# A change to a kernel

A Trainium2 kernel in Tile. Each change is traced through the code before it is run; then its result is given, and at the end why.

## The inputs

From the reference program:

~~~python
D_MODEL = 2048
BATCH = 1
SEQ = 128
DEPTH = 1
DEC_BATCH = 1
DEC_SEQ = 512
PAST_LEN = 128
GRID_W = 64
N_HEADS = 8
QK_NOPE_DIM = 128
ROPE_DIM = 64
V_DIM = 128
KV_RANK = 256
ATTN_W = N_HEADS * V_DIM
CONV_W = D_MODEL - ATTN_W
CONV_K = 3
Q_COLS = N_HEADS * (QK_NOPE_DIM + ROPE_DIM)
IN_COLS = Q_COLS + KV_RANK + ROPE_DIM + 3 * CONV_W
D_FF = -(-8 * D_MODEL // (3 * 256)) * 256
Q_BLOCK = 128
ROPE_THETA = 10000.0
EPS = 1e-6
kernel_name = "hybrid_mla_shortconv_diffusion_step"
_drawn_inputs = setup_inputs
def setup_inputs(seed: int = 0) -> dict:
    key = jax.random.key(seed)
    ks = jax.random.split(key, 24)
    f32 = jnp.float32
    def nrm(k, shape, s=1.0):
        return jax.random.normal(k, shape, f32) * s
    def gain(k, shape):
        return 1.0 + 0.05 * jax.random.normal(k, shape, f32)
    return {
        'x_prompt': nrm(ks[0], (BATCH, SEQ, D_MODEL)),
        'x_sample': nrm(ks[1], (DEC_BATCH, DEC_SEQ, D_MODEL)),
        'cache_ckv': nrm(ks[2], (DEC_BATCH, DEPTH, PAST_LEN, KV_RANK)),
        'cache_krope': nrm(ks[3], (DEC_BATCH, DEPTH, PAST_LEN, ROPE_DIM)),
        'c': nrm(ks[4], (DEC_BATCH, D_MODEL)),
        'c_ctx': nrm(ks[5], (D_MODEL,)),
        'w_ada': nrm(ks[6], (DEPTH, D_MODEL, 6 * D_MODEL), 0.5 * D_MODEL ** -0.5),
        'b_ada': nrm(ks[7], (DEPTH, 6 * D_MODEL), 0.02),
        'g_norm1': gain(ks[8], (DEPTH, D_MODEL)),
        'w_in': nrm(ks[9], (DEPTH, D_MODEL, IN_COLS), D_MODEL ** -0.5),
        'g_kv': gain(ks[10], (DEPTH, KV_RANK)),
        'w_uk': nrm(ks[11], (DEPTH, KV_RANK, N_HEADS, QK_NOPE_DIM), KV_RANK ** -0.5),
        'w_uv': nrm(ks[12], (DEPTH, KV_RANK, N_HEADS, V_DIM), KV_RANK ** -0.5),
        'w_conv': nrm(ks[13], (DEPTH, CONV_K, CONV_W), CONV_K ** -0.5),
        'g_attn_out': gain(ks[14], (DEPTH, ATTN_W)),
        'g_conv_out': gain(ks[15], (DEPTH, CONV_W)),
        'w_out': nrm(ks[16], (DEPTH, D_MODEL, D_MODEL), D_MODEL ** -0.5),
        'g_norm2': gain(ks[17], (DEPTH, D_MODEL)),
        'w_gate_up': nrm(ks[18], (DEPTH, D_MODEL, 2 * D_FF), D_MODEL ** -0.5),
        'w_down': nrm(ks[19], (DEPTH, D_FF, D_MODEL), D_FF ** -0.5),
        'g_final': gain(ks[20], (D_MODEL,)),
    }
def setup_inputs(seed=0):
    import zlib
    import numpy as np
    out = dict(_drawn_inputs(seed))
    spreads = {}
    factors = {'cache_krope': 3.351, 'g_attn_out': 5.654, 'g_conv_out': 5.62, 'g_norm2': 4.099}
    for name, (base, spread) in spreads.items():
        noise = np.random.default_rng([zlib.crc32(name.encode()), seed]).standard_normal(out[name].shape)
        drawn = base * np.exp(spread * noise) if base else spread * noise
        out[name] = __import__('jax').numpy.asarray(drawn.astype(out[name].dtype))
    for name, factor in factors.items():
        out[name] = (out[name] * factor).astype(out[name].dtype)
    return out
~~~

## The kernel

This version passes the check below.

~~~python
from contextlib import ExitStack
import numpy as np
import concourse.bacc as bacc
import concourse.bass as bass
import concourse.tile as tile
from concourse import mybir
from concourse.bass_utils import run_bass_kernel_spmd
F32 = mybir.dt.float32
F32R = mybir.dt.float32r
AF = mybir.ActivationFunctionType
ALU = mybir.AluOpType
AX = mybir.AxisListType
P = 128
D = 2048
KT = D // P
NH = 8
NOPE = 128
ROPE = 64
KVR = 256
CW = 1024
DFF = 5632
NMID = DFF // P
CHUNK = 4
NCH = NMID // CHUNK
S = 512
C = 128
QK = NOPE + ROPE
SCALE = QK ** -0.5
EPS = 1e-6
GRID_W = 64
NR, NT = 54, 6
NEARLY = 8
GROUPS = [[0]] + [[k, k + 1] for k in range(1, 15, 2)] + [[15]]
RATES = (1.25, 0.0, 1.0, 0.6, 1.6)
LAG = 1
_OFF = {}
_n = 0
for _name, _w in (("bada", 2 * 96), ("g1", 2 * KT), ("g2", 2 * KT), ("gkv", 2),
                  ("gattn", 8), ("gconv", 8), ("gfin", KT), ("wconv", 24), ("ident", P),
                  ("ctx", 2 * P), ("ctxkr", P), ("sel", 4)):
    _OFF[_name] = (_n, _n + _w)
    _n += _w
NCONST = _n
def build(nc, a):
    with tile.TileContext(nc, schedule_with_timeline_sim=True) as tc, ExitStack() as es:
        pool = es.enter_context(tc.tile_pool(name="sb", bufs=1))
        psum = es.enter_context(tc.tile_pool(name="ps", bufs=1, space=bass.MemoryType.PSUM))
        _emit(nc, tc, pool, psum, a)
class _Halves:
    def __init__(self, t0, t1):
        self.t = (t0, t1)
    def __getitem__(self, key):
        return self.t[key[1]][key[0], key[2]]
def _emit(nc, tc, pool, psum, a):
    V, A, T, G = nc.vector, nc.scalar, nc.tensor, nc.gpsimd
    def R(dtype=F32, shape=(P, 2, 320), name="r"):
        return pool.tile(list(shape), dtype, name=name, tag="R", bufs=NR)
    def T1(dtype=F32, shape=(P, 2, 320), name="t1"):
        return pool.tile(list(shape), dtype, name=name, tag="T1", bufs=NT)
    def T2(dtype=F32, shape=(P, 2, 320), name="t2"):
        return pool.tile(list(shape), dtype, name=name, tag="T2", bufs=NT)
    def tagged(tag, shape, bufs, dtype=F32):
        return pool.tile(list(shape), dtype, name=tag, tag=tag, bufs=bufs)
    def small(shape, name, bufs=2):
        return tagged(name, shape, bufs)
    def psA():
        return psum.tile([P, 2, 512], F32, name="psA", tag="psA", bufs=2)
    def psB():
        return psum.tile([P, 512], F32, name="psB", tag="psB", bufs=4)
    def sam(t):
        return t[:, :, 0:256]
    def pro(t):
        return t[:, :, 256:320]
    def row(t):
        return t[:, :, 0:320]
    def two(ap, n):
        return ap.rearrange("p (j n) -> p j n", j=2)
    PARTS = ((0, sam), (1, pro))
    def last_of(engine):
        return next(i for i in reversed(nc.cur_bb.bb.instructions) if i.engine == engine.engine)
    class after:
        def __init__(self, *ins):
            self.c = [tc.issue_after(i) for i in ins]
        def __enter__(self):
            for c in self.c:
                c.__enter__()
        def __exit__(self, *e):
            for c in self.c:
                c.__exit__(*e)
    def split(hi, lo, src):
        A.copy(hi, src)
        return V.tensor_tensor(lo, src, hi.bitcast(F32), op=ALU.subtract)
    def split_mul(hi, lo, src, s):
        A.mul(hi, src, s)
        V.scalar_tensor_tensor(lo, src, s, hi.bitcast(F32), op0=ALU.mult, op1=ALU.subtract)
    def load(src, shape):
        raw = tagged("wr", shape, 3)
        nc.sync.dma_start(raw, src)
        return raw
    def wsplit(raw):
        hi, lo = tagged("wh", raw.shape, 4, F32R), tagged("wl", raw.shape, 4, F32R)
        newest[V] = split(hi, lo, raw).ins
        background()
        return hi, lo
    def mm3(out, w, x, first, last, n=320, halves=(0, 1)):
        for i, (p, q) in enumerate(((0, 0), (0, 1), (1, 0))):
            for j in halves:
                newest[T] = T.matmul(out[:, j, 0:n], w[p], x[q][:, j, 0:n], start=first and i == 0, stop=last and i == 2).ins
    def fetch(dst, src):
        with after(newest[nc.sync]):
            newest[nc.sync] = nc.sync.dma_start(dst, src).ins
    newest = {}
    cc = pool.tile([P, KT, 2], F32, name="cc")
    newest[nc.sync] = nc.sync.dma_start(cc, a["cc"]).ins
    const = pool.tile([P, NCONST], F32, name="const")
    def cst(name, *dims):
        lo, hi = _OFF[name]
        ap = const[:, lo:hi]
        if len(dims) == 2:
            ap = ap.rearrange("p (a b) -> p a b", a=dims[0])
        return ap
    ident = cst("ident")
    bada = cst("bada", 96, 2)
    ones = pool.tile([P, P], F32, name="ones")
    G.memset(ones, 1.0)
    eps = pool.tile([P, 1], F32, name="eps")
    G.memset(eps, EPS)
    sc = pool.tile([P, KT, 2], F32, name="sc")
    scp = R(F32, (P, KT, 32))
    G.memset(scp, 0.0)
    A.activation(sc, cc, AF.Silu)
    A.copy(scp[:, :, 0:2], sc)
    mod1 = pool.tile([P, KT, 2, 2], F32, name="mod1")
    mod2 = pool.tile([P, 64, 2], F32, name="mod2")
    def rstd(ssq, width, halves=(0, 1), out=None, wide=False):
        out = out or R()
        v, t = T2(), T1()
        pa = psA() if wide else None
        ps = {j: pa[:, j, 0:320] if wide else psB()[:, 0:320] for j in halves}
        for j in halves:
            T.matmul(ps[j], ones, ssq[:, j, :], start=True, stop=True)
        for j in halves:
            A.activation(t[:, j, :], ps[j], AF.Ln, bias=eps, scale=1.0 / width)
            V.tensor_scalar(v[:, j, :], ps[j], 1.0 / width, EPS, op0=ALU.mult, op1=ALU.add)
        hs = slice(halves[0], halves[-1] + 1)
        vv, tt, oo = v[:, hs, :], t[:, hs, :], out[:, hs, :]
        A.activation(oo, tt, AF.Exp, scale=-0.5)
        V.tensor_tensor(tt, oo, oo, op=ALU.mult)
        V.scalar_tensor_tensor(tt, tt, -0.5, vv, op0=ALU.mult, op1=ALU.mult)
        V.scalar_tensor_tensor(oo, tt, 1.5, oo, op0=ALU.add, op1=ALU.mult)
        return out
    def add_sq(acc, t, first, e=G):
        if first:
            A.activation(acc, t, AF.Square)
        else:
            q = T2()
            qv = q if len(t.shape) == 3 else q[:, 0, :]
            A.activation(qv, t, AF.Square)
            e.tensor_tensor(acc, acc, qv, op=ALU.add)
    def ada1(g):
        pb = psB()
        for q in range(4):
            if q % 2:
                ws = [T2(F32, (P, 2, 256)) for _ in range(2)]
                for i in range(2):
                    fetch(ws[i], a["ada1"][g, q, :, 2 * i:2 * i + 2])
            else:
                w = tagged("wr", (P, 4, 256), 3)
                fetch(w, a["ada1"][g, q])
                ws = [w[:, 0:2], w[:, 2:4]]
            for i in range(2):
                for j in range(4):
                    T.matmul(pb[32 * j:32 * j + 32, 0:P], scp[:, 4 * q + 2 * i + j // 2, :],
                             ws[i][:, j // 2, (j % 2) * P:(j % 2 + 1) * P], start=q + i == 0, stop=q + i == 4)
        if g == 0:
            fetch(const, a["const"])
        ev = small([P, 256], "ev", 1)
        A.copy(ev[:, 0:P], pb[:, 0:P])
        T.matmul(pb[:, 256:260], ev[:, 0:P], cst("sel"), start=True, stop=True)
        b = const[:, _OFF["bada"][0]:_OFF["bada"][0] + 64].rearrange("p (s k v) -> p k s v", s=2, v=2)[:, g]
        V.tensor_tensor(mod1[:, g], two(pb[:, 256:260], 2), b, op=ALU.add)
        V.scalar_tensor_tensor(mod1[:, g, 1], mod1[:, g, 1], 1.0, cst("g1", KT, 2)[:, g, :], op0=ALU.add, op1=ALU.mult)
    def ada2(b):
        acc = [tagged("acc", (P, 512), 2) for _ in range(2)]
        for q in range(8):
            w = tagged("aw", (P, 2, 512), 2)
            nc.sync.dma_start(w, a["ada2"][b, q])
            for kk in range(2):
                k = 2 * q + kk
                with after(newest[V]):
                    for v in range(2):
                        if k == 0:
                            V.tensor_scalar(acc[v], w[:, kk], sc[:, k, v:v + 1], None, op0=ALU.mult)
                        else:
                            V.scalar_tensor_tensor(acc[v], w[:, kk], sc[:, k, v:v + 1], acc[v],
                                                   op0=ALU.mult, op1=ALU.add)
                yield
        yield
        yield
        with after(newest[T]):
            pb = psB()
            for v in range(2):
                for j in range(4):
                    T.matmul(pb[32 * j:32 * j + 32, v * P:(v + 1) * P], ones[:, 0:32], acc[v][:, j * P:(j + 1) * P],
                             start=True, stop=True)
            ev = small([P, 256], "ev", 1)
            A.copy(ev, pb[:, 0:256])
        yield
        with after(newest[T]):
            for v in range(2):
                T.transpose(pb[:, 256 + v * P:256 + (v + 1) * P], ev[:, v * P:(v + 1) * P], ident)
            col = pb[:, 256:512].rearrange("p (v j x) -> p j v x", v=2, j=4)[:, :, :, 0]
            fs = slice(4 * b, 4 * b + 4)
            V.tensor_tensor(mod2[:, fs, :], col, bada[:, 32 + 4 * b:36 + 4 * b, :], op=ALU.add)
            if 8 <= b < 12:
                g = cst("g2", KT, 2)[:, 4 * (b - 8):4 * (b - 8) + 4, :]
                V.scalar_tensor_tensor(mod2[:, fs, :], mod2[:, fs, :], 1.0, g, op0=ALU.add, op1=ALU.mult)
    def ada2_steps():
        prev = iter(())
        for b in (0, 1, 2, 3, 4, 8, 5, 9, 6, 10, 7, 11, 12, 13, 14, 15):
            gen = ada2(b)
            for _ in range(16):
                next(gen)
                next(prev, None)
                yield b
            prev = gen
        for _ in prev:
            yield b
    steps = ada2_steps()
    credit = [0.0, 0.0]
    def background(rate=None):
        credit[0] += credit[1]
        while credit[0] >= 1:
            credit[0] -= 1
            next(steps, None)
    def rest_of_background():
        for _ in steps:
            pass
    def modulate(xk, sh, sc_):
        hi, lo = R(F32R, (P, 2, 322)), R(F32R, (P, 2, 322))
        for v, f in PARTS:
            split_mul(f(hi), f(lo), f(xk), sc_[:, v:v + 1])
        split(hi[:, :, 320:322], lo[:, :, 320:322], sh.unsqueeze(2).broadcast_to([P, 2, 2]))
        return hi, lo
    def scaled(ps, r, out=None):
        t, c2 = out or T1(), small([P, 2], "c2", 4)
        if isinstance(ps, _Halves):
            for j in range(2):
                V.tensor_tensor(t[:, j, :], ps[:, j, 0:320], r[:, j, :], op=ALU.mult)
                V.tensor_copy(c2[:, j:j + 1], ps[:, j, 320:321])
        else:
            V.tensor_tensor(t, row(ps), r, op=ALU.mult)
            V.tensor_copy(c2, ps[:, :, 320])
        return t, c2
    def finish(ps, r, out=None):
        t, c2 = scaled(ps, r)
        o = R() if out is None else None
        for v, f in PARTS:
            A.activation(f(o) if out is None else out[v], f(t), AF.Identity, bias=c2[:, v:v + 1])
        return o
    hs = []
    part = [None] * NEARLY
    ssq = R()
    ada1(0)
    for gi, ks in enumerate(GROUPS):
        ws = {}
        for k in ks:
            x = T1()
            fetch(x, a["x"][k])
            raw = tagged("aw", (P, NEARLY, P), 2)
            fetch(raw, a["w_early"][k])
            hs.append(modulate(x, mod1[:, k, 0], mod1[:, k, 1]))
            add_sq(ssq, x, k == 0)
            for i in range(2):
                ws[k, i] = wsplit(raw[:, 4 * i:4 * i + 4, :])
        if gi + 1 < len(GROUPS):
            for k in GROUPS[gi + 1]:
                ada1(k)
        for m in range(NEARLY):
            ps = psA()
            for k in ks:
                mm3(ps, [t[:, m % 4, :] for t in ws[k, m // 4]], hs[k], k == ks[0], k == ks[-1], 322)
            if gi == 0:
                part[m] = R(F32, (P, 2, 322))
                V.tensor_copy(part[m], ps[:, :, 0:322])
            else:
                V.tensor_tensor(part[m], ps[:, :, 0:322], part[m], op=ALU.add)
    r1 = rstd(ssq, D)
    cos, sin = R(F32, (P, 2, 256)), R(F32, (P, 2, 256))
    nc.sync.dma_start(cos, a["rope"][0])
    nc.sync.dma_start(sin, a["rope"][1])
    def rope(p):
        o, t = R(), T2(F32, (P, 2, 256))
        V.tensor_tensor(sam(o), sam(p), cos, op=ALU.mult)
        for q in range(4):
            i, o_ = 32 * q, 32 * (q ^ 1)
            V.tensor_tensor(t[o_:o_ + 32], sam(p)[i:i + 32], sin[i:i + 32], op=ALU.mult)
        V.tensor_tensor(sam(o), sam(o), t, op=ALU.add)
        A.copy(pro(o), pro(p))
        return o
    ckv_h, ckv_l = [R(F32R, (P, 640)) for _ in range(2)], [R(F32R, (P, 640)) for _ in range(2)]
    ckvp = pool.tile([P, 2, C], F32, name="ckvp")
    kr_h, kr_l = R(F32R, (P, 640)), R(F32R, (P, 640))
    krp = [pool.tile([P, C], F32, name=f"krp{i}") for i in range(2)]
    qr, qn = [], []
    def early_ckv():
        ps = [finish(part[i], r1) for i in range(2)]
        q = R()
        add_sq(q, ps[0], True)
        add_sq(q, ps[1], False, V)
        rk = rstd(q, KVR)
        ctx = cst("ctx", 2, P)
        for i in range(2):
            n = T1()
            V.scalar_tensor_tensor(n, ps[i], cst("gkv")[:, i:i + 1], rk, op0=ALU.mult, op1=ALU.mult)
            split(ckv_h[i][:, 0:128], ckv_l[i][:, 0:128], ctx[:, i, :])
            split(two(ckv_h[i][:, 128:640], 256), two(ckv_l[i][:, 128:640], 256), sam(n))
            A.copy(two(ckvp[:, i, :], 64), pro(n))
        nc.scalar.dma_start(a["o_ckv"], ckvp)
    def early_kr():
        ko = rope(finish(part[2], r1))
        split(kr_h[:, 0:128], kr_l[:, 0:128], cst("ctxkr"))
        split(two(kr_h[:, 128:640], 256), two(kr_l[:, 128:640], 256), sam(ko))
        for i in range(2):
            G.memset(krp[i], 0.0)
            A.copy(two(krp[i][64 * i:64 * i + 64, :], 64), pro(ko)[64 * i:64 * i + 64])
        nc.scalar.dma_start(a["o_kr"], krp[0][0:64, :])
    def early_qr():
        qr.append(rope(finish(part[3 + len(qr)], r1)))
    def early_qn():
        qn.append(finish(part[7], r1))
    early = [early_ckv, early_kr, early_qr, early_qr, early_qr, early_qr, early_qn]
    def proj(w, xs, pieces=(0, 1), n=320):
        ps = psA()
        for i in pieces:
            raw = load(w[i], (P, 8, P))
            for kk in range(8):
                if kk % 4 == 0:
                    ws = wsplit(raw[:, kk:kk + 4, :])
                mm3(ps, [t[:, kk % 4, :] for t in ws], xs[8 * (i - pieces[0]) + kk], i == pieces[0] and kk == 0,
                    i == pieces[-1] and kk == 7, n)
        return ps
    def seq(t):
        return two(t[:, 0:S], 256), two(t[:, S:640], 64)
    credit[1] = RATES[0]
    wcv = cst("wconv", 8, 3)
    conv = []
    cssq = R()
    for c in range(8):
        z, y = T2(F32, (P, 640)), T2(F32, (P, 640))
        finish(proj(a["w_rest"][3 * c], hs, n=322), r1, seq(z))
        t, c2 = scaled(proj(a["w_rest"][3 * c + 1], hs, n=322), r1)
        for v, f in PARTS:
            V.scalar_tensor_tensor(seq(z)[v], f(t), c2[:, v:v + 1], seq(z)[v], op0=ALU.add, op1=ALU.mult)
        A.mul(y, z, wcv[:, c, 1:2])
        for lo, hi in ((0, S), (S, 640)):
            V.scalar_tensor_tensor(y[:, lo + 1:hi], z[:, lo:hi - 1], wcv[:, c, 0:1], y[:, lo + 1:hi],
                                   op0=ALU.mult, op1=ALU.add)
            V.scalar_tensor_tensor(y[:, lo:hi - 1], z[:, lo + 1:hi], wcv[:, c, 2:3], y[:, lo:hi - 1],
                                   op0=ALU.mult, op1=ALU.add)
        t, c2 = scaled(proj(a["w_rest"][3 * c + 2], hs, n=322), r1, R())
        for v, f in PARTS:
            V.scalar_tensor_tensor(f(t), f(t), c2[:, v:v + 1], seq(y)[v], op0=ALU.add, op1=ALU.mult)
        conv.append(t)
        if early:
            early.pop(0)()
        add_sq(cssq, t, c == 0)
    for h in range(1, NH):
        qn.append(finish(proj(a["w_rest"][23 + h], hs, n=322), r1))
    del hs
    rc = rstd(cssq, CW, out=cssq)
    def kv_pair(pr):
        raw = load(a["w_kv"][pr], (P, 2, 2, 256))
        uk, uv = wsplit(raw[:, 0]), wsplit(raw[:, 1])
        def keys(e):
            cs = slice(e * P, (e + 1) * P)
            ps = psA()
            for r in range(2):
                mm3(ps, [t[:, r, cs] for t in uk], (two(ckv_h[r], 320), two(ckv_l[r], 320)), r == 0, r == 1)
            kh, kl = R(F32R), R(F32R)
            split(kh, kl, row(ps))
            pb = psB()
            for r in range(2):
                T.matmul(pb[:, 0:C], raw[:, 0, r, cs], ckvp[:, r, :], start=r == 0, stop=r == 1)
            kp = small([P, C], "kp")
            A.copy(kp, pb[:, 0:C])
            return kh, kl, kp
        vh, vl = [R(F32R, (P, 5, P)) for _ in range(2)], [R(F32R, (P, 5, P)) for _ in range(2)]
        for t0 in (0, 2, 4):
            n = min(2, 5 - t0)
            pb = psB()
            pv = pb.rearrange("p (t e d) -> p t e d", t=2, e=2)
            for t in range(t0, t0 + n):
                out = pb[:, (t - t0) * 256:(t - t0 + 1) * 256]
                ts = slice(t * P, (t + 1) * P)
                for r in range(2):
                    T.matmul(out, ckv_h[r][:, ts], uv[0][:, r, :], start=r == 0, stop=False)
                    T.matmul(out, ckv_h[r][:, ts], uv[1][:, r, :], start=False, stop=False)
                    T.matmul(out, ckv_l[r][:, ts], uv[0][:, r, :], start=False, stop=r == 1)
            for e in range(2):
                split(vh[e][:, t0:t0 + n, :], vl[e][:, t0:t0 + n, :], pv[:, 0:n, e, :])
        pb = psB()
        for r in range(2):
            T.matmul(pb[:, 0:256], ckvp[:, r, :], raw[:, 1, r, :], start=r == 0, stop=r == 1)
        vp = small([P, 256], "vp")
        A.copy(vp, pb[:, 0:256])
        qp = small([P, C], "qrp")
        A.mul(two(qp, 64), pro(qr[pr]), SCALE)
        return keys, [(vh[e], vl[e], vp[:, e * P:(e + 1) * P]) for e in range(2)], qp
    def q_split(h):
        pr, e = h // 2, h % 2
        qh, ql, qs = R(F32R, (P, S)), R(F32R, (P, S)), R(F32R, (P, S))
        split_mul(two(qh, 256), two(ql, 256), sam(qn[h]), SCALE)
        a0, b0 = 64 * e, 64 * (1 - e)
        split_mul(two(qs[a0:a0 + 64, :], 256), two(qs[b0:b0 + 64, :], 256), sam(qr[pr])[a0:a0 + 64], SCALE)
        qp = small([P, C], "qnp")
        A.mul(two(qp, 64), pro(qn[h]), SCALE)
        return qh, ql, qs, qp
    anchor = []
    def softmax(s, p):
        nm, sm = small([P, 1], "nm", 4), small([P, 1], "sm", 4)
        i = V.tensor_reduce(nm, s, axis=AX.XY if len(s.shape) == 3 else AX.X, op=ALU.max, negate=True)
        anchor[:] = [A.activation(p, s, AF.Exp, bias=nm, accum_out=sm).ins, i.ins]
        V.reciprocal(sm, sm)
        V.tensor_scalar(p, p, sm, None, op0=ALU.mult)
    attn = []
    assq = R()
    def scores(h, k, q, qrp, j):
        kh, kl, kp = k
        qh, ql, qs, qnp = q
        out = []
        for t in (2 * j, 2 * j + 1):
            ts = slice(t * P, (t + 1) * P)
            ps = psA()
            for i, (st, mv) in enumerate(((qh, kh), (qh, kl), (ql, kh), (qs, two(kr_h, 320)), (qs, two(kr_l, 320)))):
                for i2 in range(2):
                    T.matmul(ps[:, i2, 0:320], st[:, ts], mv[:, i2, :], start=i == 0, stop=i == 4)
            p = T1()
            softmax(row(ps), p)
            out.append(p.rearrange("p a b -> p (a b)"))
        if j:
            pb = psB()
            T.matmul(pb[:, 0:C], qnp, kp, start=True, stop=False)
            T.matmul(pb[:, 0:C], qrp, krp[h % 2], start=False, stop=True)
            p = small([P, C], "pp")
            softmax(pb[:, 0:C], p)
            out.append(p)
        return out
    def values(h, v, j, p):
        vh, vl, vp = v
        if j == 0:
            attn.append(R())
        o = attn[h]
        po = psB()
        for k0 in (0, 2, 4):
            n = min(2, 5 - k0)
            pb = psB()
            for k in range(n):
                for t in range(2):
                    T.transpose(pb[:, k * 256 + t * P:k * 256 + (t + 1) * P], p[t][:, (k0 + k) * P:(k0 + k + 1) * P], ident)
            ph, pl = T2(F32R, (P, 2, 256)), T2(F32R, (P, 2, 256))
            split(ph[:, 0:n, :], pl[:, 0:n, :], two(pb, 256)[:, 0:n, :])
            for k in range(n):
                for i, (st, mv) in enumerate(((vh, ph), (vh, pl), (vl, ph))):
                    T.matmul(po[:, 0:256], st[:, k0 + k, :], mv[:, k, :], start=k0 + k == 0 and i == 0,
                             stop=k0 + k == 4 and i == 2)
        A.copy(o[:, j, 0:256], po[:, 0:256])
        if j:
            pb = psB()
            T.transpose(pb[:, 0:C], p[2], ident)
            pt = small([P, C], "pt")
            A.copy(pt, pb[:, 0:C])
            T.matmul(pb[:, 256:256 + C], vp, pt, start=True, stop=True)
            A.copy(pro(o), two(pb[:, 256:256 + C], 64))
            add_sq(assq, o, h == 0)
    def gains(ts, g):
        res = []
        while ts:
            hl = R(F32R), R(F32R)
            split_mul(*hl, ts.pop(0), g[:, len(res):len(res) + 1])
            res.append(hl)
        return res
    credit[1] = RATES[1]
    kv = kv_pair(0)
    k = kv[0](0)
    with after(last_of(A), last_of(V)):
        q = q_split(0)
    late = []
    todo = []
    for h in range(NH):
        for j in range(2):
            p = scores(h, k, q, kv[2], j)
            todo.append((h, kv[1][h % 2], j, p))
            if len(todo) > LAG:
                values(*todo.pop(0))
            if h == 5 and j == 0:
                late = list(anchor)
            if j == 0 and h + 1 < NH:
                with after(*anchor):
                    kv2 = kv_pair(h // 2 + 1) if h % 2 else kv
                    k2, q2 = kv2[0]((h + 1) % 2), q_split(h + 1)
        if h + 1 < NH:
            kv, k, q = kv2, k2, q2
    while todo:
        values(*todo.pop(0))
    def add_gated(ps, r, m):
        t = T1()
        V.tensor_tensor(t, row(ps), r, op=ALU.mult)
        for v, f in PARTS:
            V.scalar_tensor_tensor(f(x1[m]), f(t), mod2[:, m, v:v + 1], f(x1[m]), op0=ALU.mult, op1=ALU.add)
    x1 = []
    credit[1] = RATES[2]
    with after(*late):
        ns = gains(conv, cst("gconv"))
        del conv
        for m in range(KT):
            ps = proj(a["w_out"][m], ns, (0,))
            x1.append(R())
            nc.sync.dma_start(x1[m], a["x"][m])
            add_gated(ps, rc, m)
    with after(last_of(A), last_of(V)):
        ns = gains(attn, cst("gattn"))
    del attn
    ra = rstd(assq, CW, out=assq)
    ssq = R()
    hs = []
    ps2, raw2, ws2 = [], [], []
    def first_two(k):
        if k == 0:
            ps2.extend(_Halves(psB(), psB()) for _ in range(2))
        if k % 8 == 0:
            raw2[:] = [load(a["w_gu"][m, k // 8], (P, 8, P)) for m in range(2)]
        if k % 4 == 0:
            ws2[:] = [wsplit(t[:, k % 8:k % 8 + 4, :]) for t in raw2]
        for m in range(2):
            mm3(ps2[m], [w[:, k % 4, :] for w in ws2[m]], hs[k], k == 0, k == KT - 1, 322)
    credit[1] = RATES[3]
    for m in range(KT):
        add_gated(proj(a["w_out"][m], ns, (1,)), ra, m)
        add_sq(ssq, x1[m], m == 0, G if m < KT - 2 else V)
        hs.append(modulate(x1[m], mod2[:, 16 + m, :], mod2[:, 32 + m, :]))
        if m >= 8:
            first_two(m - 8)
    for k in range(8, KT):
        first_two(k)
    del ns
    r2 = rstd(ssq, D, wide=True)
    def gate(ps, r=None):
        s = R()
        if r is None:
            A.activation(s, row(ps), AF.Silu)
        else:
            t, c2 = scaled(ps, r)
            for v, f in PARTS:
                A.activation(f(s), f(t), AF.Silu, bias=c2[:, v:v + 1])
        return s
    def up(s, ps, r=None):
        if r is None:
            V.tensor_tensor(s, row(ps), s, op=ALU.mult)
        else:
            t, c2 = scaled(ps, r)
            for v, f in PARTS:
                V.scalar_tensor_tensor(f(s), f(t), c2[:, v:v + 1], f(s), op0=ALU.add, op1=ALU.mult)
        hl = T1(F32R), T2(F32R)
        split(*hl, s)
        return hl
    credit[1] = RATES[4]
    mids = [up(gate(ps2[0], r2), ps2[1], r2)]
    del ps2
    def mid(m, r=None):
        n = 320 if r is None else 322
        s = gate(proj(a["w_gu"][2 * m], hs, n=n), r)
        return up(s, proj(a["w_gu"][2 * m + 1], hs, n=n), r)
    def add_down(ps, m):
        for v, f in PARTS:
            V.scalar_tensor_tensor(f(x1[m]), f(ps), mod2[:, 48 + m, v:v + 1], f(x1[m]), op0=ALU.mult, op1=ALU.add)
    def down(c, mids, mps):
        for mp in mps:
            raw = load(a["w_down"][c, mp], (P, 2, CHUNK, P))
            for e in range(2):
                ps = psA()
                ws = wsplit(raw[:, e])
                for kk in range(CHUNK):
                    mm3(ps, [t[:, kk, :] for t in ws], mids[kk], kk == 0, kk == CHUNK - 1)
                add_down(ps, 2 * mp + e)
    mids += [mid(i, r2) for i in range(1, CHUNK)]
    prev, mids = mids, [mid(CHUNK, r2)]
    rest_of_background()
    for mp in range(8):
        for k in (2 * mp, 2 * mp + 1):
            xr, h = T1(), T2()
            V.tensor_tensor(xr, x1[k], r2, op=ALU.mult)
            for v, f in PARTS:
                A.activation(f(h), f(xr), AF.Identity, bias=mod2[:, 16 + k, v:v + 1], scale=mod2[:, 32 + k, v:v + 1])
            hs[k] = R(F32R), R(F32R)
            split(*hs[k], h)
        down(0, prev, (mp,))
    for c in range(1, NCH):
        if c > 1:
            mids = [mid(CHUNK * c)]
            down(c - 1, prev, range(8))
        mids += [mid(CHUNK * c + i) for i in range(1, CHUNK)]
        prev = mids
    ws = []
    for mp in range(8):
        raw = load(a["w_down"][NCH - 1, mp], (P, 2, CHUNK, P))
        for e in range(2):
            hl = [t.rearrange("p a b -> p (a b)")[:, 0:512].rearrange("p (k m) -> p k m", m=P) for t in hs[2 * mp + e]]
            split(*hl, raw[:, e])
            ws.append(hl)
    def rstd_tokens(ssq, n):
        ps, c = psB(), n // P
        v, t, y = (small([P, 3], s)[:, 0:c] for s in ("rv", "rt", "ry"))
        col = ps[:, n:n + c]
        for i in range(c):
            T.matmul(col[:, i:i + 1], ssq[:, i * P:(i + 1) * P], ones[:, 0:1], start=True, stop=True)
        A.activation(t, col, AF.Sqrt, bias=eps, scale=1.0 / D)
        V.tensor_scalar(v, col, 1.0 / D, EPS, op0=ALU.mult, op1=ALU.add)
        V.reciprocal(y, t)
        V.tensor_tensor(t, y, y, op=ALU.mult)
        V.scalar_tensor_tensor(t, t, -0.5, v, op0=ALU.mult, op1=ALU.mult)
        V.scalar_tensor_tensor(y, t, 1.5, y, op0=ALU.add, op1=ALU.mult)
        for i in range(c):
            T.matmul(ps[:, i * P:(i + 1) * P], y[:, i:i + 1].broadcast_to([P, P]), ident, start=True, stop=True)
        return ps[:, 0:n]
    def out_y(ms, cs, n, off, rf):
        o = R(F32, (P, len(ms), n), "o")
        for i, m in enumerate(ms):
            V.scalar_tensor_tensor(two(o[:, i], n // 2), x1[m][:, :, cs], cst("gfin")[:, m:m + 1], two(rf, n // 2),
                                   op0=ALU.mult, op1=ALU.mult)
        nc.sync.dma_start(a["o_y"][:, ms[0]:ms[-1] + 1, off:off + n], o)
    rf = None
    for c0, c1, off in ((128, 320, 0), (0, 128, 384)):
        n = 2 * (c1 - c0)
        fssq = R(F32, (P, n))
        for m in range(KT):
            pb = psB()
            for kk in range(CHUNK):
                for i, (p, q) in enumerate(((0, 0), (0, 1), (1, 0))):
                    T.matmul(two(pb[:, 0:n], n // 2), ws[m][p][:, kk, :], mids[kk][q][:, :, c0:c1],
                             start=kk + i == 0, stop=kk == CHUNK - 1 and i == 2)
            newest[T] = last_of(T)
            for v, lo, hi in ((0, c0, min(c1, 256)), (1, 256, c1)):
                if lo < hi:
                    xo = x1[m][:, :, lo:hi]
                    V.scalar_tensor_tensor(xo, two(pb[:, 0:n], n // 2)[:, :, lo - c0:hi - c0], mod2[:, 48 + m, v:v + 1], xo,
                                           op0=ALU.mult, op1=ALU.add)
            sq = two(fssq if m == 0 else T2(F32, (P, n)), n // 2)
            A.activation(sq, x1[m][:, :, c0:c1], AF.Square)
            newest[V] = last_of(V)
            if m:
                e = V if m > KT - 3 else G
                e.tensor_tensor(two(fssq, n // 2), two(fssq, n // 2), sq, op=ALU.add)
            if off and m == 2:
                with after(newest[T]):
                    rf = rstd_tokens(last, 384)
            if off and m >= 4:
                with after(newest[V]):
                    for i in range((m - 4) * 4 // 3, (m - 3) * 4 // 3):
                        out_y([i], slice(128, 320), 384, 0, rf)
        last = fssq
    rf = rstd_tokens(last, 256)
    for ms in ([0], [1], [2, 3], [4, 5], [6, 7], [8, 9], [10, 11], [12, 13], [14], [15]):
        out_y(ms, slice(0, 128), 256, 384, rf)
def _cols(w, m):
    return np.ascontiguousarray(w.reshape(2, 8, P, m, P).transpose(3, 0, 2, 1, 4))
def _feat(v):
    return v.reshape(-1, P).T
def _select():
    s = np.zeros((P, 4), np.float32)
    for j in range(4):
        for v in range(2):
            s[32 * j + v, 2 * (j % 2) + v] = 1.0
    return s
def _tables():
    rows = S // GRID_W
    row = np.repeat(np.arange(rows, dtype=np.float32), GRID_W)
    col = np.tile(np.arange(GRID_W, dtype=np.float32), rows)
    nf = ROPE // 4
    inv = np.float32(10000.0) ** (-np.arange(nf, dtype=np.float32) / np.float32(nf))
    ang = np.concatenate([row[:, None] * inv, col[:, None] * inv], axis=-1).astype(np.float32)
    cos, sin = np.cos(ang).T, np.sin(ang).T
    return np.ascontiguousarray(np.stack([np.concatenate([cos] * 4), np.concatenate([sin, -sin] * 2)])
                                .reshape(2, P, 2, 256).astype(np.float32))
def _arrays(i):
    i = {k: np.asarray(v) for k, v in i.items()}
    d = {}
    xs, xp = i["x_sample"][0], i["x_prompt"][0]
    x = np.concatenate([xs[:256], xp[:64], xs[256:], xp[64:]])
    d["x"] = np.ascontiguousarray(x.T.reshape(KT, P, 2, 320))
    dup = lambda v: np.repeat(_feat(v)[:, :, None], 2, axis=2).reshape(P, -1)
    ctxT = i["cache_ckv"][0, 0].T
    krT = i["cache_krope"][0, 0].T
    d["const"] = np.ascontiguousarray(np.concatenate([
        dup(i["b_ada"][0]), dup(i["g_norm1"][0]), dup(i["g_norm2"][0]),
        _feat(i["g_kv"][0]), _feat(i["g_attn_out"][0]), _feat(i["g_conv_out"][0]), _feat(i["g_final"]),
        i["w_conv"][0].T.reshape(8, P, 3).transpose(1, 0, 2).reshape(P, -1),
        np.eye(P, dtype=np.float32),
        ctxT.reshape(2, P, P).transpose(1, 0, 2).reshape(P, -1),
        np.concatenate([krT, krT]),
        _select(),
    ], axis=1))
    d["cc"] = np.ascontiguousarray(np.stack([_feat(i["c"][0]), _feat(i["c_ctx"])], axis=2))
    wa = i["w_ada"][0]
    d["ada1"] = np.ascontiguousarray(wa[:, :2 * D].reshape(4, 4, P, 2, KT, P).transpose(4, 0, 2, 1, 3, 5)
                                     .reshape(KT, 4, P, 4, 256))
    d["ada2"] = np.ascontiguousarray(wa[:, 2 * D:].reshape(8, 2, P, 16, 512).transpose(3, 0, 2, 1, 4))
    w = i["w_in"][0]
    o1 = NH * QK
    o2 = o1 + KVR
    o3 = o2 + ROPE
    heads = w[:, :o1].reshape(D, NH, QK)
    kr = w[:, o2:o3]
    early = np.concatenate([w[:, o1:o2], kr, kr, heads[:, :, NOPE:].reshape(D, -1), heads[:, :NEARLY - 7, :NOPE].reshape(D, -1)], axis=1)
    d["w_early"] = np.ascontiguousarray(early.reshape(KT, P, NEARLY, P))
    bg, cg, u = (w[:, o3 + n * CW:o3 + (n + 1) * CW].reshape(D, 8, P) for n in range(3))
    trip = np.stack([u, cg, bg], axis=2).reshape(D, -1)
    d["w_rest"] = _cols(np.concatenate([trip, heads[:, NEARLY - 7:, :NOPE].reshape(D, -1)], axis=1), 39 - NEARLY)
    uk, uv = i["w_uk"][0].reshape(2, P, 4, 256), i["w_uv"][0].reshape(2, P, 4, 256)
    d["w_kv"] = np.ascontiguousarray(np.stack([uk, uv]).transpose(3, 2, 0, 1, 4))
    wo = i["w_out"][0]
    d["w_out"] = _cols(np.concatenate([wo[CW:], wo[:CW]]), KT)
    gu = i["w_gate_up"][0].reshape(D, 2, NMID, P).transpose(0, 2, 1, 3).reshape(D, -1)
    d["w_gu"] = _cols(gu, 2 * NMID)
    d["w_down"] = np.ascontiguousarray(i["w_down"][0].reshape(NCH, CHUNK, P, 8, 2, P).transpose(0, 3, 2, 4, 1, 5))
    d["rope"] = _tables()
    return d
_OUTS = {"o_y": (P, KT, S + C), "o_ckv": (P, 2, C), "o_kr": (ROPE, C)}
def kernel(**inputs):
    arrays = _arrays(inputs)
    nc = bacc.Bacc("TRN2", target_bir_lowering=False, num_devices=1, dynamic_dma_scratch_size=1024)
    aps = {n: nc.dram_tensor(n, v.shape, F32, kind="ExternalInput").ap() for n, v in arrays.items()}
    for n, s in _OUTS.items():
        aps[n] = nc.dram_tensor(n, s, F32, kind="ExternalOutput").ap()
    build(nc, aps)
    res = run_bass_kernel_spmd(nc, [arrays], core_ids=[0]).results[0]
    y = res["o_y"].transpose(1, 0, 2).reshape(D, S + C)
    a, b = y[:, :384].reshape(D, 2, 192), y[:, 384:].reshape(D, 2, P)
    ys = np.ascontiguousarray(np.concatenate([b, a[:, :, :P]], axis=2).reshape(D, S).T)[None]
    yp = np.ascontiguousarray(a[:, :, P:].reshape(D, C).T)[None]
    ckv = np.ascontiguousarray(res["o_ckv"].transpose(2, 1, 0).reshape(C, KVR))[None, None]
    kr = np.ascontiguousarray(res["o_kr"].T)[None, None]
    return yp, ys, ckv, kr
~~~

## The check

Each version is built for the chip and then run in the instruction-level simulator with its race detector on. The run must end, and the outputs must be finite and agree with the reference within bounds. A version can fail by a data race, a semaphore race, a deadlock, NaN or inf, wrong values, a read of memory that it has not written, or a refusal by the build. The simulator fills memory that was never written with NaN and refuses most reads of bytes that still belong to an earlier tile. Tile gives a tile its slot at its first write; tiles of one tag take their slots in the order in which the code first writes them, while other ready work may be reordered; a deadlock over slots is found when the kernel is built. The race detector takes semaphore waits and drains, with what follows from them, as order. Queue order serves between TensorE's matmuls and transposes, except in the row-tile case below; on another engine it does not order a compute instruction's write after an earlier compute instruction's read, whatever the distance. It also counts as data races, when nothing orders them, two engines on one PSUM bank and 32-partition quadrant, reads included; two matmuls from different row tiles of one tiling mode into one bank and quadrant; and two Pool instructions in which different Q7 cores both read or both write the same 16 partitions, the cores being counted from each operand's start partition. A wait on an engine's compute instruction covers its earlier compute instructions. Most reads of SBUF or PSUM bytes last written under another tensor's name are refused, padding included.

## Change 1, to the kernel above

~~~diff
--- before.py
+++ after.py
@@ -28,19 +28,20 @@
 SCALE = QK ** -0.5
 EPS = 1e-6
 GRID_W = 64
-NR, NT = 54, 6
+NR, NT = 55, 6
 NEARLY = 8
-GROUPS = [[0]] + [[k, k + 1] for k in range(1, 15, 2)] + [[15]]
-RATES = (1.25, 0.0, 1.0, 0.6, 1.6)
+GROUPS = [(k, k + 1) for k in range(0, KT, 2)]
+RATES = (1.3, 0.0, 1.3, 0.5, 1.0)
 LAG = 1
 _OFF = {}
-_n = 0
-for _name, _w in (("bada", 2 * 96), ("g1", 2 * KT), ("g2", 2 * KT), ("gkv", 2),
-                  ("gattn", 8), ("gconv", 8), ("gfin", KT), ("wconv", 24), ("ident", P),
-                  ("ctx", 2 * P), ("ctxkr", P), ("sel", 4)):
-    _OFF[_name] = (_n, _n + _w)
-    _n += _w
-NCONST = _n
+def _columns(*names):
+    n = 0
+    for name, w in names:
+        _OFF[name] = (n, n + w)
+        n += w
+    return n
+NFIRST = _columns(("bada1", 2 * 32), ("g1", 2 * KT), ("gkv", 2), ("ctx", 2 * P), ("ctxkr", P), ("sel", 4))
+NCONST = _columns(("bada2", 2 * 64), ("g2", 2 * KT), ("gattn", 8), ("gconv", 8), ("gfin", KT), ("wconv", 24), ("ident", P))
 def build(nc, a):
     with tile.TileContext(nc, schedule_with_timeline_sim=True) as tc, ExitStack() as es:
         pool = es.enter_context(tc.tile_pool(name="sb", bufs=1))
@@ -113,14 +114,15 @@
     cc = pool.tile([P, KT, 2], F32, name="cc")
     newest[nc.sync] = nc.sync.dma_start(cc, a["cc"]).ins
     const = pool.tile([P, NCONST], F32, name="const")
+    const1 = R(F32, (P, NFIRST))
     def cst(name, *dims):
         lo, hi = _OFF[name]
-        ap = const[:, lo:hi]
+        ap = (const1 if name in ("bada1", "g1", "gkv", "ctx", "ctxkr", "sel") else const)[:, lo:hi]
         if len(dims) == 2:
             ap = ap.rearrange("p (a b) -> p a b", a=dims[0])
         return ap
     ident = cst("ident")
-    bada = cst("bada", 96, 2)
+    bada = cst("bada2", 64, 2)
     ones = pool.tile([P, P], F32, name="ones")
     G.memset(ones, 1.0)
     eps = pool.tile([P, 1], F32, name="eps")
@@ -173,11 +175,11 @@
                     T.matmul(pb[32 * j:32 * j + 32, 0:P], scp[:, 4 * q + 2 * i + j // 2, :],
                              ws[i][:, j // 2, (j % 2) * P:(j % 2 + 1) * P], start=q + i == 0, stop=q + i == 4)
         if g == 0:
-            fetch(const, a["const"])
+            fetch(const1, a["const1"])
         ev = small([P, 256], "ev", 1)
         A.copy(ev[:, 0:P], pb[:, 0:P])
         T.matmul(pb[:, 256:260], ev[:, 0:P], cst("sel"), start=True, stop=True)
-        b = const[:, _OFF["bada"][0]:_OFF["bada"][0] + 64].rearrange("p (s k v) -> p k s v", s=2, v=2)[:, g]
+        b = cst("bada1").rearrange("p (s k v) -> p k s v", s=2, v=2)[:, g]
         V.tensor_tensor(mod1[:, g], two(pb[:, 256:260], 2), b, op=ALU.add)
         V.scalar_tensor_tensor(mod1[:, g, 1], mod1[:, g, 1], 1.0, cst("g1", KT, 2)[:, g, :], op0=ALU.add, op1=ALU.mult)
     def ada2(b):
@@ -211,7 +213,7 @@
                 T.transpose(pb[:, 256 + v * P:256 + (v + 1) * P], ev[:, v * P:(v + 1) * P], ident)
             col = pb[:, 256:512].rearrange("p (v j x) -> p j v x", v=2, j=4)[:, :, :, 0]
             fs = slice(4 * b, 4 * b + 4)
-            V.tensor_tensor(mod2[:, fs, :], col, bada[:, 32 + 4 * b:36 + 4 * b, :], op=ALU.add)
+            V.tensor_tensor(mod2[:, fs, :], col, bada[:, 4 * b:4 * b + 4, :], op=ALU.add)
             if 8 <= b < 12:
                 g = cst("g2", KT, 2)[:, 4 * (b - 8):4 * (b - 8) + 4, :]
                 V.scalar_tensor_tensor(mod2[:, fs, :], mod2[:, fs, :], 1.0, g, op0=ALU.add, op1=ALU.mult)
@@ -286,6 +288,7 @@
             else:
                 V.tensor_tensor(part[m], ps[:, :, 0:322], part[m], op=ALU.add)
     r1 = rstd(ssq, D)
+    nc.sync.dma_start(const, a["const"])
     cos, sin = R(F32, (P, 2, 256)), R(F32, (P, 2, 256))
     nc.sync.dma_start(cos, a["rope"][0])
     nc.sync.dma_start(sin, a["rope"][1])
@@ -473,13 +476,10 @@
             T.matmul(pb[:, 256:256 + C], vp, pt, start=True, stop=True)
             A.copy(pro(o), two(pb[:, 256:256 + C], 64))
             add_sq(assq, o, h == 0)
-    def gains(ts, g):
-        res = []
-        while ts:
-            hl = R(F32R), R(F32R)
-            split_mul(*hl, ts.pop(0), g[:, len(res):len(res) + 1])
-            res.append(hl)
-        return res
+    def gain(t, g):
+        hl = R(F32R), R(F32R)
+        split_mul(*hl, t, g)
+        return hl
     credit[1] = RATES[1]
     kv = kv_pair(0)
     k = kv[0](0)
@@ -493,7 +493,7 @@
             todo.append((h, kv[1][h % 2], j, p))
             if len(todo) > LAG:
                 values(*todo.pop(0))
-            if h == 5 and j == 0:
+            if h == 6 and j == 0:
                 late = list(anchor)
             if j == 0 and h + 1 < NH:
                 with after(*anchor):
@@ -510,18 +510,23 @@
             V.scalar_tensor_tensor(f(x1[m]), f(t), mod2[:, m, v:v + 1], f(x1[m]), op0=ALU.mult, op1=ALU.add)
     x1 = []
     credit[1] = RATES[2]
+    na = []
     with after(*late):
-        ns = gains(conv, cst("gconv"))
-        del conv
+        nv = []
+        for k in range(8):
+            nv.append(gain(conv.pop(0), cst("gconv")[:, k:k + 1]))
         for m in range(KT):
-            ps = proj(a["w_out"][m], ns, (0,))
+            ps = proj(a["w_out"][m], nv, (0,))
             x1.append(R())
             nc.sync.dma_start(x1[m], a["x"][m])
             add_gated(ps, rc, m)
-    with after(last_of(A), last_of(V)):
-        ns = gains(attn, cst("gattn"))
-    del attn
-    ra = rstd(assq, CW, out=assq)
+            if m >= 8:
+                with after(last_of(A), last_of(V)):
+                    na.append(gain(attn.pop(0), cst("gattn")[:, m - 8:m - 7]))
+            if m == 12:
+                with after(newest[T]):
+                    ra = rstd(assq, CW, out=assq)
+    del nv
     ssq = R()
     hs = []
     ps2, raw2, ws2 = [], [], []
@@ -536,14 +541,14 @@
             mm3(ps2[m], [w[:, k % 4, :] for w in ws2[m]], hs[k], k == 0, k == KT - 1, 322)
     credit[1] = RATES[3]
     for m in range(KT):
-        add_gated(proj(a["w_out"][m], ns, (1,)), ra, m)
+        add_gated(proj(a["w_out"][m], na, (1,)), ra, m)
         add_sq(ssq, x1[m], m == 0, G if m < KT - 2 else V)
         hs.append(modulate(x1[m], mod2[:, 16 + m, :], mod2[:, 32 + m, :]))
         if m >= 8:
             first_two(m - 8)
     for k in range(8, KT):
         first_two(k)
-    del ns
+    del na
     r2 = rstd(ssq, D, wide=True)
     def gate(ps, r=None):
         s = R()
@@ -691,14 +696,17 @@
     dup = lambda v: np.repeat(_feat(v)[:, :, None], 2, axis=2).reshape(P, -1)
     ctxT = i["cache_ckv"][0, 0].T
     krT = i["cache_krope"][0, 0].T
-    d["const"] = np.ascontiguousarray(np.concatenate([
-        dup(i["b_ada"][0]), dup(i["g_norm1"][0]), dup(i["g_norm2"][0]),
-        _feat(i["g_kv"][0]), _feat(i["g_attn_out"][0]), _feat(i["g_conv_out"][0]), _feat(i["g_final"]),
-        i["w_conv"][0].T.reshape(8, P, 3).transpose(1, 0, 2).reshape(P, -1),
-        np.eye(P, dtype=np.float32),
+    bada = dup(i["b_ada"][0])
+    d["const1"] = np.ascontiguousarray(np.concatenate([
+        bada[:, :64], dup(i["g_norm1"][0]), _feat(i["g_kv"][0]),
         ctxT.reshape(2, P, P).transpose(1, 0, 2).reshape(P, -1),
         np.concatenate([krT, krT]),
         _select(),
+    ], axis=1))
+    d["const"] = np.ascontiguousarray(np.concatenate([
+        bada[:, 64:], dup(i["g_norm2"][0]), _feat(i["g_attn_out"][0]), _feat(i["g_conv_out"][0]), _feat(i["g_final"]),
+        i["w_conv"][0].T.reshape(8, P, 3).transpose(1, 0, 2).reshape(P, -1),
+        np.eye(P, dtype=np.float32),
     ], axis=1))
     d["cc"] = np.ascontiguousarray(np.stack([_feat(i["c"][0]), _feat(i["c_ctx"])], axis=2))
     wa = i["w_ada"][0]
~~~

### Trace

1. The diff, hunk by hunk.
 - Constants: `NR` 54 to 55 (tag `R`), `GROUPS` becomes eight pairs from `(0, 1)`, `RATES` changes. `_OFF` is split into `NFIRST` and `NCONST`.
 - `const1 = R(F32, (P, NFIRST))` is added, and `cst` picks between `const1` and `const`. `bada` now covers 64 pairs.
 - `ada1`: fetches `const1` at g == 0 and reads `cst("bada1")`.
 - `ada2`: the `bada` index loses its 32 offset.
 - After `r1`, `nc.sync.dma_start(const, a["const"])`.
 - `gains` becomes `gain`, one pair of `R` tiles per call.
 - `late` is taken at h == 6 instead of 5.
 - The w_out first half: `nv` is built, then `na` from m = 8, with `ra` at m == 12.
 - The second half uses `na`.
 - Host: `const1` and `const` arrays.

2. Column counts. `NFIRST` = 64+32+2+256+128+4 = 486. The host `const1` is 64 (`bada[:, :64]`) + 32 + 2 + 256 + 128 + 4 = 486, in the same order. `NCONST` = 128+32+8+8+16+24+128 = 344, and the host gives bada's remaining 128, then g2, gattn, gconv, gfin, wconv, ident in that order. Both DMAs match in shape. The arrays reach `aps` through `arrays.items()`. Closed.

3. Space per partition, since `NR` grows. Tag `R` has its largest tile at 2*322*4 = 2576 B, 2592 when padded to 32 B. 55 * 2592 = 142560. T1 and T2: 6 * 2560 each, 30720. wr 12288, wh and wl 16384, acc 4096, aw 8192. Running total 214240. cc 128, const 1376, ones 512, eps 32, sc 128, mod1 256, mod2 512: 217184. ev 1024, c2 128, ckvp 1024, krp 1024, kp 1024, vp 2048, qrp and qnp 2048, nm and sm 256, pp and pt 2048, rv/rt/ry 192: 228000. The Trainium skill's SBUF page gives 224 KiB = 229376 active. With the 1024 B scratch that `dynamic_dma_scratch_size=1024` requests, at most 228352 remain. The sum fits by at most 352 B, provided the scratch costs just that. The old sum was 227360, so the freed 1952 B of `const` nearly pay for the slot.

4. Are the constants written before they are read? `cst("ident")` and `cst("bada2", 64, 2)` at the top only form access patterns. `const1` readers: `ada1`, `early_ckv` (`gkv`, `ctx`) and `early_kr` (`ctxkr`), all after the fetch in `ada1(0)`. `const` readers: `ada2` via `ident`, `bada`, `g2`, then wconv, gconv, gattn, gfin. `ada2` runs only through `background()`, and `credit` is [0.0, 0.0] until `credit[1] = RATES[0]`, set after the DMA of `const`. Closed.

5. `ada2` index: `mod2[:, 4b:4b+4]` takes `bada[:, 4b:4b+4, :]`. At b = 15 this is 60:64 of 64. Formerly 32+60 = 92:96 of 96, the same host columns. Closed.

6. The new grouping. `GROUPS` = (0,1), (2,3), ..., (14,15). Does each `mod1[:, k]` get written before `modulate` reads it? The only writers of `mod1` are in `ada1(g)`: `V.tensor_tensor(mod1[:, g], ...)` and `V.scalar_tensor_tensor(mod1[:, g, 1], ...)`. The callers of `ada1` are two lines: `ada1(0)` just before the loop, unchanged and not in the diff, and inside the loop `for k in GROUPS[gi + 1]: ada1(k)`.

7. Trips by hand.
 - Before: g = 0. Written: `mod1[:, 0]`.
 - gi = 0, ks = (0, 1): k = 0 reads `mod1[:, 0, 0]` and `mod1[:, 0, 1]`, written. k = 1 runs `hs.append(modulate(x, mod1[:, 1, 0], mod1[:, 1, 1]))`. No call `ada1(1)` precedes it. Afterwards `ada1(2)` and `ada1(3)` run.
 - gi = 3, ks = (6, 7): both were written on trip gi = 2.
 - gi = 7, ks = (14, 15): written on trip gi = 6; no next group.
 The calls made are 0, 2, 3, ..., 15: fifteen of sixteen. `ada1(1)` is never called. In the old list the first group was `[0]`, and its trip called `ada1` for 1 and 2.

8. Could another write cover `mod1[:, 1]`? `mod1` is its own untagged tile with no memset. `ada1(0)` writes floats 0..3 of a partition; `mod1[:, 1]` is floats 4..7. `ada1(2)` starts at float 8. Its bytes belong to one tile of one name, so no earlier tile's data sits there. They hold the simulator's NaN fill.

9. What the read does. `split_mul` for k = 1: `A.mul(hi, src, s)` with `s = mod1[:, 1, 1, v:v+1]`, NaN. The Trainium skill's ScalarE page describes scale as a factor of the affine, so `hi` is NaN everywhere; `lo` follows. `split(hi[:, :, 320:322], ...)` copies `mod1[:, 1, 0]`, also NaN. `mm3` multiplies `hs[1]` into all eight `part[m]`, and later into every `proj(..., hs)`. From there NaN reaches `ckvp`, written to `o_ckv`, and `o_y`. No schedule avoids it.

10. Remaining places: `R` slots. Late in the projections, hs 32 + r1 + cssq + ckv 4 + kr 2 + qr 4 + conv 8 = 52, plus `qn`. `const1` is dead after `early_kr` at c = 1. Slots run out at 55, but pending heads can wait in T1, c2 and psA until head 7's matmuls free `hs`; one slot more than before helps. At c = 0 the peak is about 52. No deadlock here.

11. `nv`/`na`: at the end of the first half nv 16 + na 16 + x1 16 + ra + rc = 50, under 55. `attn.pop(0)` is called for m = 8..15, eight times, indices 0..7. `ra` at m == 12 comes after all `add_sq(assq, ...)`, so `assq` is complete; it is read in the second half only. Moving `late` to h == 6 only delays work. Closed.

12. Weighing: one fault, certain on every schedule and met in the first group: `mod1[:, 1]` is read without a writer because `ada1(1)` is lost. The build sees a tile that has a slot and other writers, so a refusal there is less likely. In the simulator the bytes are NaN fill, so the forecast is NaN appearing at the k = 1 `A.mul`; being named as a read of unwritten memory is the nearest alternative label.

Verdict before the run: it produces NaN or inf (chance of passing: 2 in 100).

### Result

The version read memory that it had not written, or went out of bounds.

~~~text
RuntimeError: Attempt to read data for sbuf tensor mod1_74 (id: 13) accessed memory that's uninitialized
~~~

## Trying a fix

Steps 6 to 9 found this: the uninitialized tensor `mod1_74` is `mod1`, whose `mod1[:, 1]` has no writer because `ada1(1)` is never called. A repair must call `ada1` for every member of the first group before the loop, keeping the paired `GROUPS`.

~~~diff
--- before.py
+++ after.py
@@ -264,5 +264,6 @@
     part = [None] * NEARLY
     ssq = R()
-    ada1(0)
+    for k in GROUPS[0]:
+        ada1(k)
     for gi, ks in enumerate(GROUPS):
         ws = {}
~~~

All sixteen `ada1` calls are now made, each before its `modulate`. The added call only rotates `wr`, `T2`, `psB` and `ev`, as later pairs do, and takes no space. A race behind the first fault remains possible. For `mod2`, phase one gives 161 background steps and the first w_out half brings about 202; block 11 needs 196, so its reads in the second half follow their writes. A pass is likely. Chance of passing: 87 in 100.

The patched version passed the check.

The pass confirms that the missing call was the fault and that no second one hid behind it in the check. The patch cures it: the 16 slices get their writer before use. It keeps the paired `GROUPS` and gives up nothing of the change. The forecast's "before the loop" is stricter than needed: a call `ada1(1)` in the first trip, ahead of the `modulate` for k = 1, would serve too. The forecast's 161, 202 and 196 recount rightly from the code; the patched version was not run on a chip.

## Why change 1 failed

The rule comes from the check: for most reads, memory must be written before it is read, and a write to neighbouring slices of the same tile does not count. A chip would be harmed too (not run): by the code, stale bytes would serve as scale and shift for feature tile 1 and enter every `part[m]`.

The trace in hindsight. The cause was found: steps 6 and 7 decided it, and they hold. The kind of failure was misnamed. Step 12 is false in "the forecast is NaN appearing at the k = 1 `A.mul`": the simulator refused the read as uninitialized, the label that the step had put second, and no NaN was reported. Step 9's spread of NaN to `o_ckv` and `o_y` was therefore not run.

Step 4 is not exact in "`ada2` runs only through `background()`": `rest_of_background()` drives it too, and `values` and `rstd_tokens` also read `ident`. All of these come after the DMA of `const`, so its conclusion stands.

The recount of step 3's sums holds: 228000 bytes, and 227360 before; its scratch cost was an assumption. The patched version keeps `NR` at 55 and the `nv`/`na` order and passes, which settles the doubts over space and slots in steps 3, 10 and 11 for build and simulator.

To carry over. When a loop that prepares the next group's data has its groups resized, list every index the preparing call receives, the prologue included, and check that each index a group reads, the first group's included, was prepared by a call that comes before the read.
